# A change to a kernel

A Trainium2 kernel in Tile. Each change is traced through the code before it is run; then its result is given, and at the end why.

## The inputs

From the reference program:

~~~python
D_MODEL = 1024
BATCH = 1
SEQ = 512
DEPTH = 2
N_EVEN = (DEPTH + 1) // 2
N_ODD = DEPTH // 2
NORM_EPS = 1e-6
SSD_HEAD_DIM = 64
SSD_HEADS = 16
SSD_GROUPS = 2
SSD_HEADS_PER_GROUP = SSD_HEADS // SSD_GROUPS
SSD_STATE = 128
SSD_CHUNK = 128
CONV_WIDTH = 4
D_SSM = SSD_HEADS * SSD_HEAD_DIM
CONV_DIM = D_SSM + 2 * SSD_GROUPS * SSD_STATE
GLA_HEADS = 4
GLA_KEY_DIM = D_MODEL // 2
GLA_VAL_DIM = D_MODEL
GLA_HEAD_K = GLA_KEY_DIM // GLA_HEADS
GLA_HEAD_V = GLA_VAL_DIM // GLA_HEADS
GLA_GATE_RANK = 16
GLA_GATE_NORM = 16.0
GLA_CHUNK = 64
IN_SIZES = (D_SSM, CONV_DIM, SSD_HEADS, GLA_KEY_DIM, GLA_KEY_DIM, GLA_VAL_DIM, GLA_VAL_DIM, GLA_GATE_RANK)
IN_COLS = sum(IN_SIZES)
MIX_WIDTH = D_SSM + GLA_VAL_DIM
MLA_HEADS = 16
MLA_NOPE = 64
MLA_ROPE = 32
MLA_V = 64
MLA_Q_RANK = 384
MLA_KV_RANK = 256
ROPE_THETA = 10000.0
ATTN_BLOCK = 128
FFN_HIDDEN = -(-(8 * D_MODEL) // (3 * 256)) * 256
kernel_name = 'hybrid_ssd_gla_mla_trunk'
~~~

The reference program's inputs, by name, type and shape:

~~~text
x: float32 [1, 512, 1024]
mix_norm_even: float32 [1, 1024]
w_in_even: float32 [1, 1024, 5664]
conv_w: float32 [1, 4, 1536]
conv_b: float32 [1, 1536]
dt_bias: float32 [1, 16]
a_log: float32 [1, 16]
d_skip: float32 [1, 16]
ssd_norm: float32 [1, 1024]
gla_gk_w2: float32 [1, 16, 512]
gla_gk_b: float32 [1, 512]
gla_norm: float32 [1, 256]
w_out_even: float32 [1, 2048, 1024]
mix_norm_odd: float32 [1, 1024]
w_dqkv: float32 [1, 1024, 672]
q_lora_norm: float32 [1, 384]
w_uq: float32 [1, 384, 1536]
kv_lora_norm: float32 [1, 256]
w_ukv: float32 [1, 256, 2048]
q_nope_norm: float32 [1, 64]
q_rope_norm: float32 [1, 32]
k_nope_norm: float32 [1, 64]
k_rope_norm: float32 [1, 32]
w_o_mla: float32 [1, 1024, 1024]
ffn_norm: float32 [2, 1024]
w_gate: float32 [2, 1024, 2816]
w_up: float32 [2, 1024, 2816]
w_down: float32 [2, 2816, 1024]
~~~

## The kernel

This version passes the check below.

~~~python
from contextlib import ExitStack
import concourse.bass as bass
import concourse.tile as tile
from concourse import mybir
from concourse.masks import make_identity
from concourse._compat import with_exitstack
F32 = mybir.dt.float32
F32R = mybir.dt.float32r
I32 = mybir.dt.int32
AF = mybir.ActivationFunctionType
ALU = mybir.AluOpType
AX = mybir.AxisListType
PSUM = bass.MemoryType.PSUM
DRAM = bass.MemoryType.DRAM
P = 128
T = 512
D = 1024
KD = 8
HID = 2816
KH = HID // P
EPS = 1e-6
AHEAD = 100
VALUES = (2, 3, 6, 7)
SC, PT = 6, 4
NACC = 3
PROJ = (0, 2)
R0F = 6
PV = {}
_n = 0
for _name, _cols in (
    ("n_even", 8), ("n_odd", 8), ("n_ffn", 16), ("ssd_norm", 8), ("gla_norm", 2),
    ("conv_w", 48), ("conv_b", 12), ("d_skip", 8), ("gk_b", 4), ("q_lora", 3),
    ("kv_lora", 2), ("q_gain", 1), ("k_gain", 1),
):
    PV[_name] = _n
    _n += _cols
NPV = _n
@with_exitstack
def kernel_body(ctx: ExitStack, tc: tile.TileContext, A, yT, stop=99):
    nc = tc.nc
    V, S, G, E = nc.vector, nc.scalar, nc.gpsimd, nc.tensor
    const = ctx.enter_context(tc.tile_pool(name="const", bufs=1))
    res = ctx.enter_context(tc.tile_pool(name="res", bufs=1))
    wp = ctx.enter_context(tc.tile_pool(name="wp", bufs=3))
    pacc = ctx.enter_context(tc.tile_pool(name="pacc", bufs=NACC, space=PSUM))
    dpool = ctx.enter_context(tc.tile_pool(name="dpool", bufs=1, space=DRAM))
    cnt = [0]
    def nm(s):
        cnt[0] += 1
        return f"{s}_{cnt[0]}"
    def acc():
        return pacc.tile([P, T], F32, tag="acc", name=nm("acc"))
    phase = {}
    def open_phase(**tags):
        if phase:
            phase["pool"].__exit__(None, None, None)
        phase["pool"] = tc.tile_pool(name=nm("pph"), bufs=1, space=PSUM)
        phase["p"] = phase["pool"].__enter__()
        phase["tags"] = tags
    def aux(tag="st"):
        while isinstance(phase["tags"][tag], str):
            tag = phase["tags"][tag]
        return phase["p"].tile([P, T], F32, tag=tag, name=nm(tag), bufs=phase["tags"][tag])
    X = []
    for c in range(KD):
        t = res.tile([P, T], F32, tag=f"x{c}", name=f"x{c}")
        nc.sync.dma_start(t, A["xT"][c * P:(c + 1) * P, :])
        X.append(t)
    pv = const.tile([P, NPV], F32, name="pv")
    nc.scalar.dma_start(pv, A["pv"])
    def col(name, i=0, lo=0, hi=P):
        j = PV[name] + i
        return pv[lo:hi, j:j + 1]
    ident = const.tile([P, P], F32, name="ident")
    make_identity(nc, ident)
    ones = const.tile([P, 32], F32, name="ones")
    G.memset(ones, 1.0)
    sel = const.tile([P, 4, P], F32, name="sel")
    G.memset(sel, 0.0)
    for j in range(4):
        G.memset(sel[32 * j:32 * j + 1, j, :], 1.0)
    tri = const.tile([P, P], F32, name="tri")
    G.memset(tri, 1.0)
    G.affine_select(out=tri, in_=tri, compare_op=ALU.is_ge, fill=0.0, base=0,
                    pattern=[[1, P]], channel_multiplier=-1)
    tri_i = const.tile([P, P], I32, name="tri_i")
    G.memset(tri_i, 1)
    G.affine_select(out=tri_i, in_=tri_i, compare_op=ALU.is_ge, fill=0, base=0,
                    pattern=[[1, P]], channel_multiplier=-1)
    def split(raw_ap, th, tl, bufs, pool):
        hi = pool.tile([P, T], F32R, tag=th, name=nm(th), bufs=bufs)
        lo = pool.tile([P, T], F32R, tag=tl, name=nm(tl), bufs=bufs)
        S.copy(hi, raw_ap)
        V.tensor_tensor(lo, raw_ap, hi.bitcast(F32), ALU.subtract)
        return hi, lo
    def weight(src, kc, m):
        with tc.high_priority(offset=AHEAD):
            return weight_now(src, kc, m)
    def weight_now(src, kc, m):
        raw = wp.tile([P, KD * P], F32, tag="wraw", name=nm("wraw"), bufs=2)
        r = raw[:, :kc * m]
        nc.sync.dma_start(r.rearrange("p (k m) -> p k m", k=kc), src)
        hi = wp.tile([P, KD * P], F32R, tag="whi", name=nm("whi"))
        lo = wp.tile([P, KD * P], F32R, tag="wlo", name=nm("wlo"))
        S.copy(hi[:, :kc * m], r)
        V.tensor_tensor(lo[:, :kc * m], r, hi.bitcast(F32)[:, :kc * m], ALU.subtract)
        return (hi[:, :kc * m].rearrange("p (k m) -> p k m", k=kc),
                lo[:, :kc * m].rearrange("p (k m) -> p k m", k=kc))
    def mm3(out, ah, al, bh, bl, first, last):
        E.matmul(out, ah, bh, start=first, stop=False)
        E.matmul(out, ah, bl, start=False, stop=False)
        E.matmul(out, al, bh, start=False, stop=last)
    def dense(ps, w, xs):
        n = len(xs)
        for k, (xh, xl) in enumerate(xs):
            mm3(ps, w[0][:, k, :], w[1][:, k, :], xh, xl, k == 0, k == n - 1)
    def rsqrt(pool, m, shape, tag, ytag=""):
        h = pool.tile(shape, I32, tag=tag + "i", name=nm(tag + "i"), bufs=1)
        y = pool.tile(shape, F32, tag=tag + ytag + "y", name=nm(tag + "y"), bufs=1)
        t = pool.tile(shape, F32, tag=tag + "t", name=nm(tag + "t"), bufs=1)
        V.tensor_scalar(h, m.bitcast(I32), 1, None, ALU.logical_shift_right)
        V.tensor_scalar(y.bitcast(I32), h, -1.0, float(0x5F3759DF), ALU.mult, ALU.add)
        for _ in range(3):
            V.tensor_tensor(t, y, y, ALU.mult)
            V.scalar_tensor_tensor(t, m, -0.5, t, ALU.mult, ALU.mult)
            V.scalar_tensor_tensor(y, t, 1.5, y, ALU.add, ALU.mult)
        return y
    def rstd(ssq, n, pool, tag):
        ps = aux()
        for c in range(4):
            E.matmul(ps[32 * c:32 * c + 32, :P], ones, ssq[:, c * P:(c + 1) * P],
                     start=True, stop=True)
        m = const.tile([P, P], F32, tag="rs_m", name=nm("rs_m"))
        V.tensor_scalar(m, ps[:, :P], 1.0 / n, EPS, ALU.mult, ALU.add)
        y = rsqrt(const, m, [P, P], "rs")
        pb = aux()
        for c in range(4):
            E.matmul(pb[:, c * P:(c + 1) * P], sel[:, c, :], y, start=True, stop=True)
        R = pool.tile([P, T], F32, tag=tag, name=nm(tag), bufs=1)
        S.copy(R, pb)
        return R
    class Norm:
        def __init__(self, gain, off, pool=res):
            self.gain, self.off, self.pool = gain, off, pool
            self.parts = []
            self.ssq = None
        def add(self, c):
            x = X[c]
            hi = self.pool.tile([P, T], F32R, tag=f"xh{c}", name=nm("xh"))
            lo = self.pool.tile([P, T], F32R, tag=f"xl{c}", name=nm("xl"))
            g = col(self.gain, self.off + c)
            S.activation(hi, x, AF.Copy, scale=g)
            V.scalar_tensor_tensor(lo, x, g, hi.bitcast(F32), ALU.mult, ALU.subtract)
            self.parts.append((hi, lo))
            sq = res.tile([P, T], F32, tag="sq", name=nm("sq"), bufs=2)
            S.activation(sq, x, AF.Square)
            if self.ssq is None:
                self.ssq = sq
            else:
                V.tensor_tensor(sq, self.ssq, sq, ALU.add)
                self.ssq = sq
        def done(self):
            self.R = rstd(self.ssq, D, res, "R")
            return self.R
    def tok_scalar(R):
        ps = aux()
        for c in range(4):
            E.transpose(ps[:, c * P:(c + 1) * P], R[:, c * P:(c + 1) * P], ident)
        r = const.tile([P, 4], F32, tag="rtok", name=nm("rtok"))
        V.tensor_copy(r, ps.rearrange("p (c x) -> p c x", c=4)[:, :, 0])
        return r
    def gate(pool, tag, ps, R, bufs):
        h = pool.tile([P, T], F32, tag="cva", name=nm(tag + "h"), bufs=2)
        V.scalar_tensor_tensor(h, ps, 0.5, R, ALU.mult, ALU.mult)
        t = pool.tile([P, T], F32, tag="cvt", name=nm(tag + "t"), bufs=2)
        S.activation(t, h, AF.Tanh)
        g = pool.tile([P, T], F32, tag=tag, name=nm(tag), bufs=bufs)
        V.scalar_tensor_tensor(g, t, 1.0, h, ALU.add, ALU.mult)
        return g
    open_phase(st=1, a1=1, a2=2)
    nrm = Norm("n_even", 0)
    for c in range(KD):
        nrm.add(c)
    R = nrm.done()
    xp = nrm.parts
    def out_round(r, parts, nxt=None):
        for m2 in range(4):
            w = weight(A["w_out"][r, m2], 4, 256)
            for j in range(2):
                m = 2 * m2 + j
                ps = acc()
                dense(ps, (w[0][:, :, j * P:(j + 1) * P], w[1][:, :, j * P:(j + 1) * P]), parts)
                V.tensor_tensor(X[m], X[m], ps, ALU.add)
                if nxt is not None:
                    nxt.add(m)
    ffn_norm = Norm("n_ffn", 0)
    mixp = tc.tile_pool(name="mixp", bufs=8)
    mix = mixp.__enter__()
    def to_parts(src):
        return split(src, "mxh", "mxl", 5, mix)
    with tc.tile_pool(name="gkp", bufs=1) as gkp:
        rtok = tok_scalar(R)
        w = weight(A["w_dtgk"], KD, 48)
        ps = acc()
        dense(ps[:48], w, xp)
        dg = gkp.tile([48, T], F32, name="dg")
        V.tensor_tensor(dg, ps[:48], R[:48], ALU.mult)
        dtb = gkp.tile([P, 16], F32, name="dtb")
        nc.scalar.dma_start(dtb, A["dt_bias"].partition_broadcast(P))
        alog = gkp.tile([P, 16], F32, name="alog")
        nc.scalar.dma_start(alog, A["a_log"].partition_broadcast(P))
        ps = aux()
        for c in range(4):
            E.transpose(ps[:, 16 * c:16 * c + 16], dg[0:16, c * P:(c + 1) * P], ident[0:16, 0:16])
        dr = gkp.tile([P, 4, 16], F32, name="dr")
        V.tensor_tensor(dr, ps[:, :64].rearrange("p (c h) -> p c h", c=4),
                        dtb.unsqueeze(1).to_broadcast([P, 4, 16]), ALU.add)
        da = gkp.tile([P, 4, 16], F32, name="da")
        S.activation(da, dr, AF.Abs)
        S.activation(da, da, AF.Exp, scale=-1.0)
        db = gkp.tile([P, 4, 16], F32, name="db")
        V.tensor_scalar(db, da, 2.0, None, ALU.add)
        V.reciprocal(db, db)
        V.tensor_tensor(da, da, db, ALU.mult)
        V.tensor_tensor(db, da, da, ALU.mult)
        dp = gkp.tile([P, 4, 16], F32, name="dp")
        V.tensor_scalar(dp, db, 1.0 / 15, None, ALU.mult)
        for n in (13, 11, 9, 7, 5, 3):
            V.scalar_tensor_tensor(dp, dp, 1.0 / n, db, ALU.add, ALU.mult)
        V.scalar_tensor_tensor(dp, dp, 1.0, da, ALU.add, ALU.mult)
        V.tensor_scalar(dr, dr, 0.0, None, ALU.max)
        dt = gkp.tile([P, 4, 16], F32, name="dt")
        V.scalar_tensor_tensor(dt, dp, 2.0, dr, ALU.mult, ALU.add)
        av = gkp.tile([P, 16], F32, name="av")
        S.activation(av, alog, AF.Exp)
        at = gkp.tile([P, 4, 16], F32, name="at")
        V.scalar_tensor_tensor(at, dt, -1.0, av.unsqueeze(1).to_broadcast([P, 4, 16]),
                               ALU.mult, ALU.mult)
        ps = aux()
        for c in range(4):
            E.matmul(ps[:16, c * P:(c + 1) * P], at[:, c, :], tri, start=True, stop=True)
        acf = gkp.tile([16, T], F32, name="acf")
        V.tensor_copy(acf, ps[:16])
        acd = dpool.tile([16, T], F32, name="acd")
        nc.sync.dma_start(acd, acf)
        ps = aux()
        for c in range(4):
            E.transpose(ps[:, 16 * c:16 * c + 16], acf[:, c * P:(c + 1) * P], ident[0:16, 0:16])
        act = gkp.tile([P, 4, 16], F32, name="act")
        V.tensor_copy(act, ps[:, :64].rearrange("p (c h) -> p c h", c=4))
        with tc.tile_pool(name="ssd", bufs=2) as sp:
            cw = sp.tile([P, 60], F32, name="cw", bufs=1)
            j = PV["conv_w"]
            V.tensor_scalar(cw, pv[:, j:j + 60], 0.5, None, ALU.mult)
            def conv(i, tag, bufs):
                w = weight(A["w_xbc"][i], KD, P)
                ps = acc()
                dense(ps, w, xp)
                xpad = sp.tile([P, T + 3], F32, tag="xpad", name=nm("xpad"))
                G.memset(xpad[:, 0:3], 0.0)
                V.tensor_tensor(xpad[:, 3:], ps, R, ALU.mult)
                a = sp.tile([P, T], F32, tag="cva", name=nm("cva"))
                S.activation(a, xpad[:, 3:], AF.Identity, bias=cw[:, 48 + i:49 + i],
                             scale=cw[:, 36 + i:37 + i])
                for k in range(3):
                    V.scalar_tensor_tensor(a, xpad[:, k:k + T], cw[:, 12 * k + i:12 * k + i + 1], a,
                                           ALU.mult, ALU.add)
                t = sp.tile([P, T], F32, tag="cvt", name=nm("cvt"))
                S.activation(t, a, AF.Tanh)
                o = sp.tile([P, T], F32, tag=tag, name=nm(tag), bufs=bufs)
                V.scalar_tensor_tensor(o, t, 1.0, a, ALU.add, ALU.mult)
                return o
            def group(g):
                bT = conv(8 + g, "bT", 1)
                cT = conv(10 + g, "cT", 2)
                ps = aux("a1")
                for c in range(4):
                    E.matmul(ps[:, c * P:(c + 1) * P], bT[:, c * P:(c + 1) * P],
                             cT[:, c * P:(c + 1) * P], start=True, stop=True)
                cb = sp.tile([P, 4, P], F32, tag="cb", name=nm("cb"), bufs=1)
                V.tensor_tensor(cb, ps.rearrange("p (c l) -> p c l", c=4),
                                tri.unsqueeze(1).to_broadcast([P, 4, P]), ALU.mult)
                ps = aux("a1")
                for c in range(3):
                    E.transpose(ps[:, c * P:(c + 1) * P], bT[:, c * P:(c + 1) * P], ident)
                btok = sp.tile([P, 3, P], F32, tag="btok", name=nm("btok"), bufs=1)
                S.copy(btok, ps[:, :3 * P].rearrange("p (c l) -> p c l", c=3))
                return cb, cT, btok
            def z_gate(f):
                w = weight(A["w_z"][f], KD, P)
                ps = acc()
                dense(ps, w, xp)
                return gate(sp, "z", ps, R, 2)
            def core(f, xs, zg, cb, cT, btok):
                acb = sp.tile([P, 2, T], F32, tag="acb", name=nm("acb"))
                nc.sync.dma_start(acb, acd[2 * f:2 * f + 2, :].partition_broadcast(P))
                last = acb.rearrange("p h (c l) -> p c h l", c=4)[:, :, :, P - 1]
                te = sp.tile([P, 3, 2], F32, tag="te", name=nm("te"))
                V.tensor_tensor(te, last[:, 0:3, :], act[:, 0:3, 2 * f:2 * f + 2], ALU.subtract)
                S.activation(te, te, AF.Exp)
                cd = sp.tile([P, 2, 2], F32, tag="cd", name=nm("cd"))
                S.activation(cd, last[:, 1:3, :], AF.Exp)
                mt = sp.tile([P, 2, 4, P], F32, tag="mt", name=nm("mt"))
                for h in range(2):
                    for c in range(4):
                        S.activation(mt[:, h, c, :], acb[:, h, c * P:(c + 1) * P], AF.Relu, scale=-1.0,
                                     bias=act[:, c, 2 * f + h:2 * f + h + 1])
                S.activation(mt, mt, AF.Exp, scale=-1.0)
                for h in range(2):
                    V.tensor_tensor(mt[:, h], mt[:, h], cb, ALU.mult)
                ea = sp.tile([P, 3 * P], F32, tag="ea", name=nm("ea"))
                for h in range(2):
                    S.activation(ea[64 * h:64 * h + 64, :], acb[64 * h:64 * h + 64, h, P:], AF.Exp)
                ps = aux("a1")
                for c in range(4):
                    E.transpose(ps[:, c * P:(c + 1) * P], xs[:, c * P:(c + 1) * P], ident)
                xdt = sp.tile([P, 4, 2, 64], F32, tag="xdt", name=nm("xdt"))
                V.tensor_tensor(xdt, ps.rearrange("p (c h e) -> p c h e", c=4, h=2),
                                dt[:, :, 2 * f:2 * f + 2].unsqueeze(3).to_broadcast([P, 4, 2, 64]),
                                ALU.mult)
                xde = sp.tile([P, 3, 2, 64], F32, tag="xde", name=nm("xde"), bufs=1)
                V.tensor_tensor(xde, xdt[:, 0:3], te.unsqueeze(3).to_broadcast([P, 3, 2, 64]),
                                ALU.mult)
                pst = aux("a2")
                for c in range(3):
                    E.matmul(pst[:, c * P:(c + 1) * P], btok[:, c, :],
                             xde[:, c].rearrange("p h e -> p (h e)"), start=True, stop=True)
                hs = sp.tile([P, 3, P], F32, tag="hs", name=nm("hs"), bufs=1)
                S.copy(hs[:, 0, :], pst[:, 0:P])
                for c in (1, 2):
                    for h in range(2):
                        V.scalar_tensor_tensor(hs[:, c, 64 * h:64 * h + 64],
                                               hs[:, c - 1, 64 * h:64 * h + 64],
                                               cd[:, c - 1, h:h + 1],
                                               pst[:, c * P + 64 * h:c * P + 64 * h + 64],
                                               ALU.mult, ALU.add)
                pd = aux("a2")
                for c in range(4):
                    for h in range(2):
                        E.matmul(pd[64 * h:64 * h + 64, c * P:(c + 1) * P], xdt[:, c, h, :],
                                 mt[:, h, c, :], start=True, stop=True)
                po = aux("a2")
                for c in range(3):
                    E.matmul(po[:, c * P:(c + 1) * P], hs[:, c, :], cT[:, (c + 1) * P:(c + 2) * P],
                             start=True, stop=True)
                y = sp.tile([P, T], F32, tag="y", name=nm("y"), bufs=5)
                V.scalar_tensor_tensor(y, xs, col("d_skip", f), pd, ALU.mult, ALU.add)
                V.tensor_tensor(ea, po[:, :3 * P], ea, ALU.mult)
                V.tensor_tensor(y[:, P:], y[:, P:], ea, ALU.add)
                V.tensor_tensor(y, y, zg, ALU.mult)
                return y
            def group_norm(g, ys, ssq):
                Rg = rstd(ssq, 512, sp, "Rg")
                parts = []
                for j, y in enumerate(ys):
                    V.scalar_tensor_tensor(y, y, col("ssd_norm", 4 * g + j), Rg, ALU.mult, ALU.mult)
                    parts.append(to_parts(y))
                return parts
            vt = {}
            def values(h):
                wv = [weight(A["w_v"][h, j], 4, 256) for j in range(2)]
                v = gkp.tile([P, 4, 256], F32, name=f"v{h}")
                for i in range(4):
                    ps = acc()
                    for k in range(KD):
                        wh, wl = wv[k // 4]
                        xh, xl = xp[k]
                        mm3(ps[:, :256], xh[:, i * P:(i + 1) * P], xl[:, i * P:(i + 1) * P],
                            wh[:, k % 4, :], wl[:, k % 4, :], k == 0, k == KD - 1)
                    S.activation(v[:, i, :], ps[:, :256], AF.Copy, scale=rtok[:, i:i + 1])
                vt[h] = v
            rounds = []
            for f in range(8):
                g = f // 4
                if f % 4 == 0:
                    bc = group(g)
                    ys, ssq = [], None
                xs = conv(f, "xs", 3)
                zg = z_gate(f)
                if f == R0F:
                    out_round(0, rounds[0])
                if f in VALUES:
                    values(VALUES.index(f))
                y = core(f, xs, zg, *bc)
                ys.append(y)
                sq = res.tile([P, T], F32, tag="sq", name=nm("ysq"), bufs=2)
                S.activation(sq, y, AF.Square)
                if ssq is not None:
                    V.tensor_tensor(sq, ssq, sq, ALU.add)
                ssq = sq
                if f % 4 == 3:
                    rounds.append(group_norm(g, ys, ssq))
        with tc.tile_pool(name="gla", bufs=2) as gp:
            rmask = gp.tile([P, T], F32, name="rmask", bufs=1)
            G.memset(rmask, 1.0)
            G.memset(rmask.rearrange("p (c j) -> p c j", c=8)[:, :, 0:1], 0.0)
            w2 = gp.tile([48, T], F32, name="w2", bufs=1)
            nc.scalar.dma_start(w2[32:48, :], A["gk_w2"])
            ga = gp.tile([P, 4, T], F32, name="ga", bufs=1)
            gm = gp.tile([P, 4, T], F32, name="gm", bufs=1)
            for h in range(4):
                ps = aux()
                E.matmul(ps, w2[32:48, h * P:(h + 1) * P], dg[32:48, :], start=True, stop=True)
                S.activation(ga[:, h, :], ps, AF.Abs, bias=col("gk_b", h))
                V.tensor_scalar(gm[:, h, :], ps, col("gk_b", h), 0.0, ALU.add, ALU.min)
            S.activation(ga, ga, AF.Exp, scale=-1.0)
            S.activation(ga, ga, AF.Ln, bias=1.0)
            V.tensor_tensor(gm, gm, ga, ALU.subtract)
            for h in range(4):
                V.tensor_tensor_scan(gm[:, h, :], rmask, gm[:, h, :], 0.0, ALU.mult, ALU.add)
            gcum = gm
            scb = []
            for j in range(2):
                t = gp.tile([P, 4, P], F32, name=f"sc{j}", bufs=1)
                G.memset(t, 0.0)
                scb.append(t)
            def inner(h, after_dense=None):
                v = vt[h]
                gc = gcum[:, h, :]
                gc8 = gc.rearrange("p (c j) -> p c j", c=8)
                el = gp.tile([P, 8], F32, tag="el", name=nm("el"))
                S.activation(el, gc8[:, :, 63], AF.Exp, scale=1.0 / 16)
                el2 = el.rearrange("p (r two) -> p r two", two=2)
                w = weight(A["w_q"][h], KD, P)
                ps = acc()
                dense(ps, w, xp)
                e1 = gp.tile([P, T], F32, tag="e1", name=nm("e1"))
                S.activation(e1, gc, AF.Exp, scale=1.0 / 16)
                qd = gp.tile([P, T], F32, tag="qd", name=nm("qd"))
                V.scalar_tensor_tensor(qd, ps, P ** -0.5, R, ALU.mult, ALU.mult)
                V.tensor_tensor(qd, qd, e1, ALU.mult)
                qp = gp.tile([P, 4, 2, 64], F32, tag="qp", name=nm("qp"))
                qd4 = qd.rearrange("p (r two j) -> p r two j", r=4, two=2)
                S.copy(qp[:, :, 0, :], qd4[:, :, 0, :])
                V.tensor_tensor(qp[:, :, 1, :], qd4[:, :, 1, :],
                                el2[:, :, 0:1].to_broadcast([P, 4, 64]), ALU.mult)
                w = weight(A["w_k"][h], KD, P)
                ps = acc()
                dense(ps, w, xp)
                kr = gp.tile([P, T], F32, tag="kr", name=nm("kr"))
                V.tensor_tensor(kr, ps, R, ALU.mult)
                e2 = gp.tile([P, T], F32, tag="e1", name=nm("e1"))
                S.activation(e2, gc, AF.Exp, scale=-1.0 / 16)
                ki = gp.tile([P, T], F32, tag="ki", name=nm("ki"))
                V.tensor_tensor(ki, kr, e2, ALU.mult)
                e3 = gp.tile([P, T], F32, tag="e1", name=nm("e3"))
                V.tensor_tensor(e3.rearrange("p (c j) -> p c j", c=8),
                                gc8[:, :, 63:64].to_broadcast([P, 8, 64]), gc8, ALU.subtract)
                S.activation(e3, e3, AF.Exp, scale=1.0 / 16)
                ke = kr
                V.tensor_tensor(ke, kr, e3, ALU.mult)
                kp = gp.tile([P, 4, 2, 64], F32, tag="kp", name=nm("kp"))
                ke4 = ke.rearrange("p (r two j) -> p r two j", r=4, two=2)
                V.tensor_tensor(kp[:, :, 0, :], ke4[:, :, 0, :],
                                el2[:, :, 1:2].to_broadcast([P, 4, 64]), ALU.mult)
                S.copy(kp[:, :, 1, :], ke4[:, :, 1, :])
                if after_dense is not None:
                    after_dense()
                ps = aux("a1")
                for r in range(4):
                    a, b, d = r * P, r * P + 64, r * P + P
                    E.matmul(ps[0:64, a:b], ki[:, a:b], qd[:, a:b], start=True, stop=True)
                    E.matmul(ps[64:P, b:d], ki[:, b:d], qd[:, b:d], start=True, stop=True)
                    E.matmul(ps[0:64, b:d], ke[:, a:b], qd[:, b:d], start=True, stop=True)
                sc = scb[h % 2]
                ps4 = ps.rearrange("p (r q) -> p r q", r=4)
                V.copy_predicated(sc[0:64], tri_i[0:64].unsqueeze(1).to_broadcast([64, 4, P]), ps4[0:64])
                V.copy_predicated(sc[64:P, :, 64:P],
                                  tri_i[64:P, 64:P].unsqueeze(1).to_broadcast([64, 4, 64]),
                                  ps4[64:P, :, 64:P])
                ps = aux("a1")
                for r in range(3):
                    E.transpose(ps[:, r * P:(r + 1) * P], kp[:, r].rearrange("p two j -> p (two j)"), ident)
                kt = gp.tile([P, 3, P], F32, tag="kt", name=nm("kt"), bufs=1)
                S.copy(kt, ps[:, :3 * P].rearrange("p (r d) -> p r d", r=3))
                ed = gp.tile([P, 4], F32, tag="ed", name=nm("ed"))
                V.tensor_tensor(ed, el2[:, :, 0], el2[:, :, 1], ALU.mult)
                st = gp.tile([P, 3, 256], F32, tag="st", name=nm("st"), bufs=1)
                for r in range(3):
                    ps = aux("a2")
                    E.matmul(ps[:, :256], kt[:, r, :], v[:, r, :], start=True, stop=True)
                    if r == 0:
                        S.copy(st[:, 0, :], ps[:, :256])
                    else:
                        V.scalar_tensor_tensor(st[:, r, :], st[:, r - 1, :], ed[:, r:r + 1], ps[:, :256],
                                               ALU.mult, ALU.add)
                os, ssq = [], None
                for e in range(2):
                    ps = aux("a2")
                    for r in range(4):
                        o = ps[:, r * P:(r + 1) * P]
                        E.matmul(o, v[:, r, e * P:(e + 1) * P], sc[:, r, :], start=True, stop=(r == 0))
                        if r:
                            E.matmul(o, st[:, r - 1, e * P:(e + 1) * P],
                                     qp[:, r].rearrange("p two j -> p (two j)"), start=False, stop=True)
                    o = gp.tile([P, T], F32, tag="o", name=nm("o"), bufs=4)
                    S.copy(o, ps)
                    os.append(o)
                    sq = res.tile([P, T], F32, tag="sq", name=nm("osq"), bufs=2)
                    S.activation(sq, o, AF.Square)
                    if e:
                        V.tensor_tensor(sq, sq, ssq, ALU.add)
                    ssq = sq
                Ro = rstd(ssq, 256, gp, "Ro")
                for e in range(2):
                    V.scalar_tensor_tensor(os[e], os[e], col("gla_norm", e), Ro, ALU.mult, ALU.mult)
                return os
            def outer(h, os):
                parts = []
                for e in range(2):
                    w = weight(A["w_g"][2 * h + e], KD, P)
                    ps = acc()
                    dense(ps, w, xp)
                    gg = gate(gp, "g", ps, R, 1)
                    V.tensor_tensor(os[e], os[e], gg, ALU.mult)
                    parts.append(to_parts(os[e]))
                return parts
            o0 = inner(0, lambda: out_round(1, rounds[1]))
            o1 = inner(1)
            p01 = outer(0, o0)
            o2 = inner(2)
            p01 += outer(1, o1)
            o3 = inner(3)
            p23 = outer(2, o2)
            out_round(2, p01)
            p23 += outer(3, o3)
            out_round(3, p23, ffn_norm)
    mixp.__exit__(None, None, None)
    def ffn(layer, norm, nxt, held):
        open_phase(st=1)
        R = norm.done()
        xp = norm.parts
        with tc.tile_pool(name="ffn", bufs=2) as fp:
            hid = []
            for c in range(KH):
                w = weight(A["w_gate"][layer, c], KD, P)
                pg = acc()
                dense(pg, w, xp)
                w = weight(A["w_up"][layer, c], KD, P)
                pu = acc()
                dense(pu, w, xp)
                g = fp.tile([P, T], F32, tag="fg", name=nm("fg"))
                V.tensor_tensor(g, pg, R, ALU.mult)
                S.activation(g, g, AF.Silu)
                u = fp.tile([P, T], F32, tag="fu", name=nm("fu"))
                V.tensor_tensor(u, pu, R, ALU.mult)
                V.tensor_tensor(u, u, g, ALU.mult)
                if c < held:
                    hid.append(split(u, f"xh{c}", f"xl{c}", 1, res))
                else:
                    hid.append(split(u, "fhh", "fhl", KH - held, fp))
            for m in range(KD):
                ps = acc()
                k0 = 0
                for j, n in enumerate((8, 8, 6)):
                    w = weight(A["w_down"][layer, m][:, k0:k0 + n, :], n, P)
                    for k in range(n):
                        mm3(ps, w[0][:, k, :], w[1][:, k, :], *hid[k0 + k], k0 + k == 0, k0 + k == KH - 1)
                    k0 += n
                V.tensor_tensor(X[m], X[m], ps, ALU.add)
                if nxt is not None:
                    nxt.add(m)
                else:
                    nc.sync.dma_start(yT[m * P:(m + 1) * P, :], X[m])
    mla_norm = Norm("n_odd", 0)
    ffn(0, ffn_norm, mla_norm if stop > 1 else None, 0)
    if stop <= 1:
        phase["pool"].__exit__(None, None, None)
        return
    open_phase(sco=2, ptr=2, po=1, st="sco")
    R = mla_norm.done()
    xp = mla_norm.parts
    with tc.tile_pool(name="mla", bufs=2) as mp, tc.tile_pool(name="mla1", bufs=1) as m1:
        r1 = tok_scalar(R)
        tabs = []
        for who in ("q", "k"):
            gr = m1.tile([P, 32], F32, name="gr" + who)
            nc.scalar.dma_start(gr, A[who + "_rope_norm"].partition_broadcast(P))
            cs = m1.tile([P, 2, 4, 32], F32, name="cs" + who)
            nc.scalar.dma_start(cs, A["rope"])
            V.tensor_tensor(cs[:, 0], cs[:, 0], gr.unsqueeze(1).to_broadcast([P, 4, 32]), ALU.mult)
            V.tensor_tensor(cs[:, 1, :, 0:16], cs[:, 1, :, 0:16],
                            gr[:, 16:32].unsqueeze(1).to_broadcast([P, 4, 16]), ALU.mult)
            V.tensor_tensor(cs[:, 1, :, 16:32], cs[:, 1, :, 16:32],
                            gr[:, 0:16].unsqueeze(1).to_broadcast([P, 4, 16]), ALU.mult)
            tabs.append(cs)
        am = m1.tile([P, T], F32, name="am")
        G.memset(am, 0.0)
        G.affine_select(out=am[:, 3 * P:], in_=am[:, 3 * P:], compare_op=ALU.is_ge, fill=-1e30, base=0,
                        pattern=[[-1, P]], channel_multiplier=1)
        w = weight(A["w_kr"], KD, 32)
        ps = acc()
        dense(ps[:32], w, xp)
        krr = m1.tile([32, T], F32, name="krr")
        V.tensor_copy(krr, ps[:32])
        lora, cf = {}, {}
        for who, n0, n in (("q", 0, 3), ("kv", 3, 2)):
            lora[who], ssq = [], None
            for c in range(n):
                w = weight(A["w_dqkv"][n0 + c], KD, P)
                ps = acc()
                dense(ps, w, xp)
                hi = m1.tile([P, T], F32R, name=nm("lh"))
                lo = m1.tile([P, T], F32R, name=nm("ll"))
                g = col(who + "_lora", c)
                S.activation(hi, ps, AF.Copy, scale=g)
                V.scalar_tensor_tensor(lo, ps, g, hi.bitcast(F32), ALU.mult, ALU.subtract)
                lora[who].append((hi, lo))
                sq = mp.tile([P, T], F32, tag="lsq", name=nm("lsq"))
                S.activation(sq, ps, AF.Square)
                if ssq is not None:
                    V.tensor_tensor(sq, sq, ssq, ALU.add)
                ssq = sq
            ps = aux()
            for i in range(4):
                E.matmul(ps[:, i:i + 1], ssq[:, i * P:(i + 1) * P], ones[:, 0:1], start=True, stop=True)
            lm = m1.tile([P, 4], F32, tag="lm", name=nm("lm"))
            V.scalar_tensor_tensor(lm, ps[:, 0:4], 1.0 / (n * P), r1, ALU.mult, ALU.mult)
            V.tensor_tensor(lm, lm, r1, ALU.mult)
            V.tensor_scalar(lm, lm, EPS, None, ALU.add)
            f = rsqrt(m1, lm, [P, 4], "lr", who)
            V.tensor_tensor(f, f, r1, ALU.mult)
            cf[who] = f
        def rope(dst, src, tab, shape):
            h = shape[2]
            ra = tab[:, 0].unsqueeze(2).to_broadcast(shape)
            rb = tab[:, 1].unsqueeze(2).to_broadcast(shape)
            t = mp.tile(shape, F32, tag=f"rt{h}", name=nm("rt"), bufs=1)
            V.tensor_tensor(t[:, :, :, 0:16], src[:, :, :, 16:32], rb[:, :, :, 0:16], ALU.mult)
            V.tensor_tensor(t[:, :, :, 16:32], src[:, :, :, 0:16], rb[:, :, :, 16:32], ALU.mult)
            V.tensor_tensor(dst, src, ra, ALU.mult)
            V.tensor_tensor(dst, dst, t, ALU.add)
        ps = aux()
        for i in range(4):
            E.transpose(ps[:, 32 * i:32 * i + 32], krr[:, i * P:(i + 1) * P], ident[0:32, 0:32])
        kt = m1.tile([P, 4, 1, 32], F32, name="krtok")
        V.tensor_tensor(kt[:, :, 0, :], ps[:, :P].rearrange("p (i r) -> p i r", i=4),
                        r1.unsqueeze(2).to_broadcast([P, 4, 32]), ALU.mult)
        ksq = m1.tile([P, 4, 32], F32, name="krsq")
        V.tensor_tensor(ksq, kt[:, :, 0, :], kt[:, :, 0, :], ALU.mult)
        km = m1.tile([P, 4], F32, tag="lm", name="krm")
        V.tensor_reduce(km, ksq, AX.X, ALU.add)
        V.tensor_scalar(km, km, 1.0 / 32, EPS, ALU.mult, ALU.add)
        kf = rsqrt(m1, km, [P, 4], "lr", "kr")
        V.tensor_tensor(kt[:, :, 0, :], kt[:, :, 0, :], kf.unsqueeze(2).to_broadcast([P, 4, 32]), ALU.mult)
        kro = m1.tile([P, 4, 1, 32], F32, name="kro")
        rope(kro, kt, tabs[1], [P, 4, 1, 32])
        ps = aux()
        for i in range(4):
            E.transpose(ps[0:32, i * P:(i + 1) * P], kro[:, i, 0, :], ident)
        NK = 6
        kT = []
        for j in range(NK):
            t = m1.tile([96, T], F32, name=f"kT{j}")
            if j == 0:
                S.copy(t[64:96, :], ps[0:32, :])
            else:
                G.tensor_copy(t[64:96, :], kT[0][64:96, :])
            kT.append(t)
        scale = 96 ** -0.5
        oparts = []
        def project(g):
            qs = mp.tile([P, 4, 4, 96], F32, tag="qs", name=nm("qs"))
            wqs = [weight(A["w_uq"][g, :, k0:k0 + n], n, 384) for k0, n in ((0, 2), (2, 1))]
            for i in range(4):
                ps = acc()
                for k in range(3):
                    lh, ll = lora["q"][k]
                    wh, wl = wqs[k // 2]
                    mm3(ps[:, :384], lh[:, i * P:(i + 1) * P], ll[:, i * P:(i + 1) * P],
                        wh[:, k % 2, :], wl[:, k % 2, :], k == 0, k == 2)
                S.activation(qs[:, i].rearrange("p h d -> p (h d)"), ps[:, :384], AF.Copy,
                             scale=cf["q"][:, i:i + 1])
            wkv = weight(A["w_ukv"][g], 2, 512)
            ks = mp.tile([P, 4, 4, 64], F32, tag="ks", name=nm("ks"))
            v = mp.tile([P, 4, 4, 64], F32, tag="v", name=nm("v"), bufs=3)
            for i in range(4):
                ps = acc()
                for k in range(2):
                    lh, ll = lora["kv"][k]
                    mm3(ps, lh[:, i * P:(i + 1) * P], ll[:, i * P:(i + 1) * P],
                        wkv[0][:, k, :], wkv[1][:, k, :], k == 0, k == 1)
                p3 = ps.rearrange("p (w h d) -> p w h d", w=2, h=4)
                S.activation(ks[:, i], p3[:, 0], AF.Copy, scale=cf["kv"][:, i:i + 1])
                V.tensor_scalar(v[:, i], p3[:, 1], cf["kv"][:, i:i + 1], None, ALU.mult)
            sq = mp.tile([P, 16, 96], F32, tag="sq", name=nm("sq"), bufs=1)
            st = mp.tile([P, 3, 16], F32, tag="st", name=nm("st"))
            S.activation(sq, qs.rearrange("p i h d -> p (i h) d"), AF.Square)
            V.tensor_reduce(st[:, 0], sq[:, :, 0:64], AX.X, ALU.add)
            V.tensor_reduce(st[:, 1], sq[:, :, 64:96], AX.X, ALU.add)
            S.activation(sq[:, :, 0:64], ks.rearrange("p i h d -> p (i h) d"), AF.Square)
            V.tensor_reduce(st[:, 2], sq[:, :, 0:64], AX.X, ALU.add)
            for j, n in enumerate((64, 32, 64)):
                V.tensor_scalar(st[:, j], st[:, j], 1.0 / n, EPS, ALU.mult, ALU.add)
            rf = rsqrt(mp, st, [P, 3, 16], "hr")
            q2 = qs.rearrange("p i h d -> p (i h) d")
            V.tensor_tensor(q2[:, :, 0:64], q2[:, :, 0:64],
                            rf[:, 0].unsqueeze(2).to_broadcast([P, 16, 64]), ALU.mult)
            rr = mp.tile([P, 16, 32], F32, tag="rr", name=nm("rr"), bufs=1)
            V.tensor_tensor(rr, q2[:, :, 64:96],
                            rf[:, 1].unsqueeze(2).to_broadcast([P, 16, 32]), ALU.mult)
            rope(qs[:, :, :, 64:96], rr.rearrange("p (i h) d -> p i h d", i=4), tabs[0], [P, 4, 4, 32])
            k2 = ks.rearrange("p i h d -> p (i h) d")
            V.tensor_tensor(k2, k2, rf[:, 2].unsqueeze(2).to_broadcast([P, 16, 64]), ALU.mult)
            return qs, ks, v
        def prepare(g, hp, qs, ks, v):
            ps = acc()
            for i in range(4):
                E.transpose(ps[:, i * P:(i + 1) * P],
                            ks[:, i, 2 * hp:2 * hp + 2, :].rearrange("p h d -> p (h d)"), ident)
            kts, qts = [], []
            for j in range(2):
                t = kT[(4 * g + 2 * hp + j) % NK]
                kts.append(t)
                if j == 0:
                    S.activation(t[0:64, :], ps[0:64, :], AF.Copy, scale=col("k_gain", 0, 0, 64))
                else:
                    V.tensor_scalar(t[0:64, :], ps[64:P, :], col("k_gain", 0, 64, P), None, ALU.mult)
            for j in range(2):
                ps = acc()
                for i in range(4):
                    E.transpose(ps[0:96, i * P:(i + 1) * P], qs[:, i, 2 * hp + j, :], ident)
                qT = mp.tile([96, T], F32, tag="qT", name=nm("qT"), bufs=4)
                S.activation(qT, ps[0:96, :], AF.Copy, scale=col("q_gain", 0, 0, 96))
                qts.append(qT)
            return kts, qts
        def attend(g, hp, v, kts, qts):
            po = aux("po")
            for b in range(4):
                n = (b + 1) * P
                pts = []
                for j in range(2):
                    ps = aux("sco")
                    E.matmul(ps[:, :n], qts[j][:, b * P:(b + 1) * P], kts[j][:, :n], start=True, stop=True)
                    sc = mp.tile([P, T], F32, tag="sc", name=nm("sc"), bufs=SC)
                    mx = mp.tile([P, 2], F32, tag="mx", name=nm("mx"), bufs=SC)
                    V.tensor_tensor_reduce(sc[:, :n], ps[:, :n], am[:, T - n:], -scale, 3e38,
                                           ALU.add, ALU.min, mx[:, 0:1])
                    S.activation(sc[:, :n], sc[:, :n], AF.Exp, bias=mx[:, 0:1], scale=-1.0,
                                 accum_out=mx[:, 1:2])
                    V.reciprocal(mx[:, 1:2], mx[:, 1:2])
                    V.tensor_scalar(sc[:, :n], sc[:, :n], mx[:, 1:2], None, ALU.mult)
                    ps = aux("ptr")
                    for kb in range(b + 1):
                        E.transpose(ps[:, kb * P:(kb + 1) * P], sc[:, kb * P:(kb + 1) * P], ident)
                    pt = mp.tile([P, T], F32, tag="pt", name=nm("pt"), bufs=PT)
                    if True:
                        S.copy(pt[:, :n], ps[:, :n])
                    else:
                        V.tensor_copy(pt[:, :n], ps[:, :n])
                    pts.append(pt)
                for kb in range(b + 1):
                    for j in range(2):
                        E.matmul(po[64 * j:64 * j + 64, b * P:(b + 1) * P], v[:, kb, 2 * hp + j, :],
                                 pts[j][:, kb * P:(kb + 1) * P], start=(kb == 0), stop=(kb == b))
            c = 2 * g + hp
            oparts.append(split(po, f"xh{c}", f"xl{c}", 1, res))
        def o_round(r, nxt=None):
            for m2 in range(4):
                w = weight(A["w_o"][r, m2], 4, 256)
                for j in range(2):
                    m = 2 * m2 + j
                    ps = acc()
                    dense(ps, (w[0][:, :, j * P:(j + 1) * P], w[1][:, :, j * P:(j + 1) * P]),
                          oparts[4 * r:4 * r + 4])
                    V.tensor_tensor(X[m], X[m], ps, ALU.add)
                    if nxt is not None:
                        nxt.add(m)
        pr = {0: project(0), 1: project(1)}
        ready = prepare(0, 0, *pr[0])
        for p in range(8):
            g, hp = divmod(p, 2)
            cur = ready
            if p < 7:
                ready = prepare((p + 1) // 2, (p + 1) % 2, *pr[(p + 1) // 2])
            attend(g, hp, pr[g][2], *cur)
            if p in PROJ:
                pr[2 + PROJ.index(p)] = project(2 + PROJ.index(p))
            if p == 3:
                o_round(0)
    with tc.tile_pool(name="xw2", bufs=1) as xw2:
        ffn_norm = Norm("n_ffn", 8, xw2)
        o_round(1, ffn_norm)
        ffn(1, ffn_norm, None, KD)
    phase["pool"].__exit__(None, None, None)
def _layout(inp):
    import numpy as np
    f = np.float32
    i = {k: np.asarray(v) for k, v in inp.items()}
    def pieces(w, kc, m):
        return np.ascontiguousarray(w.reshape(kc, P, -1, m).transpose(2, 1, 0, 3))
    a = {"xT": np.ascontiguousarray(i["x"][0].T)}
    win = i["w_in_even"][0]
    z, xbc, dt, q, k, v, g, gk = np.split(win, np.cumsum([1024, 1536, 16, 512, 512, 1024, 1024]), axis=1)
    a["w_z"] = pieces(z, KD, P)
    a["w_xbc"] = pieces(xbc, KD, P)
    a["w_dtgk"] = pieces(np.concatenate([dt, np.zeros((D, 16), f), gk], axis=1), KD, 48)[0]
    a["w_q"] = pieces(q, KD, P)
    a["w_k"] = pieces(k, KD, P)
    a["w_v"] = np.ascontiguousarray(v.reshape(2, 4, P, 4, 256).transpose(3, 0, 2, 1, 4))
    a["w_g"] = pieces(g, KD, P)
    a["w_out"] = np.ascontiguousarray(i["w_out_even"][0].reshape(4, 4, P, 4, 256).transpose(0, 3, 2, 1, 4))
    a["w_gate"] = np.stack([pieces(w, KD, P) for w in i["w_gate"]])
    a["w_up"] = np.stack([pieces(w, KD, P) for w in i["w_up"]])
    a["w_down"] = np.stack([pieces(w, KH, P) for w in i["w_down"]])
    wd = i["w_dqkv"][0]
    a["w_dqkv"] = pieces(wd[:, :640], KD, P)
    a["w_kr"] = pieces(wd[:, 640:], KD, 32)[0]
    a["w_uq"] = pieces(i["w_uq"][0], 3, 384)
    a["w_ukv"] = np.ascontiguousarray(
        i["w_ukv"][0].reshape(2, P, 4, 4, 2, 64).transpose(2, 1, 0, 4, 3, 5).reshape(4, P, 2, 512))
    a["w_o"] = np.ascontiguousarray(i["w_o_mla"][0].reshape(2, 4, P, 4, 256).transpose(0, 3, 2, 1, 4))
    def cols(vec):
        return vec.reshape(-1, P).T
    one = np.ones(32, f)
    qg = np.concatenate([i["q_nope_norm"][0], one, one])
    kg = np.concatenate([i["k_nope_norm"][0], i["k_nope_norm"][0]])
    pv = [
        cols(i["mix_norm_even"][0]), cols(i["mix_norm_odd"][0]), cols(i["ffn_norm"][0]), cols(i["ffn_norm"][1]),
        cols(i["ssd_norm"][0]), cols(i["gla_norm"][0]),
        *[cols(i["conv_w"][0][t]) for t in range(4)], cols(i["conv_b"][0]),
        cols(np.repeat(i["d_skip"][0], 64)), cols(i["gla_gk_b"][0]), cols(i["q_lora_norm"][0]),
        cols(i["kv_lora_norm"][0]), cols(qg), cols(kg),
    ]
    a["pv"] = np.ascontiguousarray(np.concatenate(pv, axis=1))
    for n, s in (("dt_bias", "dt_bias"), ("a_log", "a_log"), ("q_rope_norm", "q_rope_norm"),
                 ("k_rope_norm", "k_rope_norm")):
        a[n] = np.ascontiguousarray(i[s][0])
    a["gk_w2"] = np.ascontiguousarray(i["gla_gk_w2"][0])
    inv = (f(1.0) / np.power(f(10000.0), np.arange(0, 32, 2, dtype=f) / f(32))).astype(f)
    ang = np.arange(T, dtype=f)[:, None] * inv[None, :]
    c, s = np.cos(ang), np.sin(ang)
    tab = np.stack([np.concatenate([c, c], 1), np.concatenate([-s, s], 1)])
    a["rope"] = np.ascontiguousarray(tab.reshape(2, 4, P, 32).transpose(2, 0, 1, 3).astype(f))
    return a
def kernel(**inputs):
    import numpy as _np
    import concourse.bacc as _bacc
    import concourse.tile as _tile
    from concourse.bass_utils import run_bass_kernel_spmd as _run
    laid = _layout(inputs)
    nc = _bacc.Bacc("TRN2", target_bir_lowering=False, num_devices=1)
    arrays, args = {}, {}
    for name, a in laid.items():
        arrays[f"in_{name}_dram"] = a
        args[name] = nc.dram_tensor(f"in_{name}_dram", a.shape, mybir.dt.from_np(a.dtype), kind="ExternalInput").ap()
    out = nc.dram_tensor("out_0_dram", (D, T), F32, kind="ExternalOutput").ap()
    with _tile.TileContext(nc) as tc:
        kernel_body(tc, args, out)
    r = _run(nc, [arrays], core_ids=[0])
    y = r.results[0]["out_0_dram"]
    return _np.ascontiguousarray(y.T)[None]
~~~

## The check

Each version is built for the chip and then run in the instruction-level simulator with its race detector on. The run must end, and the outputs must be finite and agree with the reference within bounds. A version can fail by a data race, a semaphore race, a deadlock, NaN or inf, wrong values, a read of memory that it has not written, or a refusal by the build. The simulator fills memory that was never written with NaN and refuses most reads of bytes that still belong to an earlier tile. Tile gives a tile its slot at its first write; tiles of one tag take their slots in the order in which the code first writes them, while other ready work may be reordered; a deadlock over slots is found when the kernel is built.

## Change 1, to the kernel above

~~~diff
--- before.py
+++ after.py
@@ -20,11 +20,11 @@
 KH = HID // P
 EPS = 1e-6
 AHEAD = 100
-VALUES = (2, 3, 6, 7)
+VALUES = (2, 3, 7)
 SC, PT = 6, 4
 NACC = 3
 PROJ = (0, 2)
-R0F = 6
+R0F = 7
 PV = {}
 _n = 0
 for _name, _cols in (
@@ -73,6 +73,8 @@
         return pv[lo:hi, j:j + 1]
     ident = const.tile([P, P], F32, name="ident")
     make_identity(nc, ident)
+    stack = const.tile([P, 32], F32, name="stack")
+    V.tensor_reduce(stack, ident.rearrange("p (j i) -> p i j", j=4), AX.X, ALU.add)
     ones = const.tile([P, 32], F32, name="ones")
     G.memset(ones, 1.0)
     sel = const.tile([P, 4, P], F32, name="sel")
@@ -114,6 +116,12 @@
         n = len(xs)
         for k, (xh, xl) in enumerate(xs):
             mm3(ps, w[0][:, k, :], w[1][:, k, :], xh, xl, k == 0, k == n - 1)
+    def dense32(ps, w, xs):
+        for k0 in (0, 4):
+            for i, (a, b) in enumerate(((0, 0), (0, 1), (1, 0))):
+                for j in range(4):
+                    E.matmul(ps[32 * j:32 * j + 32], w[a][:, k0 + j, :], xs[k0 + j][b],
+                             start=(k0 == 0 and i == 0), stop=(k0 == 4 and i == 2))
     def rsqrt(pool, m, shape, tag, ytag=""):
         h = pool.tile(shape, I32, tag=tag + "i", name=nm(tag + "i"), bufs=1)
         y = pool.tile(shape, F32, tag=tag + ytag + "y", name=nm(tag + "y"), bufs=1)
@@ -200,18 +208,19 @@
         return split(src, "mxh", "mxl", 5, mix)
     with tc.tile_pool(name="gkp", bufs=1) as gkp:
         rtok = tok_scalar(R)
-        w = weight(A["w_dtgk"], KD, 48)
+        w = weight(A["w_dtgk"], KD, 32)
         ps = acc()
-        dense(ps[:48], w, xp)
-        dg = gkp.tile([48, T], F32, name="dg")
-        V.tensor_tensor(dg, ps[:48], R[:48], ALU.mult)
+        dense32(ps, w, xp)
+        dg = gkp.tile([P, T], F32, name="dg")
+        V.tensor_tensor(dg, ps, R, ALU.mult)
         dtb = gkp.tile([P, 16], F32, name="dtb")
         nc.scalar.dma_start(dtb, A["dt_bias"].partition_broadcast(P))
         alog = gkp.tile([P, 16], F32, name="alog")
         nc.scalar.dma_start(alog, A["a_log"].partition_broadcast(P))
         ps = aux()
         for c in range(4):
-            E.transpose(ps[:, 16 * c:16 * c + 16], dg[0:16, c * P:(c + 1) * P], ident[0:16, 0:16])
+            E.matmul(ps[:, 16 * c:16 * c + 16], dg[:, c * P:(c + 1) * P], stack[:, 0:16],
+                     start=True, stop=True)
         dr = gkp.tile([P, 4, 16], F32, name="dr")
         V.tensor_tensor(dr, ps[:, :64].rearrange("p (c h) -> p c h", c=4),
                         dtb.unsqueeze(1).to_broadcast([P, 4, 16]), ALU.add)
@@ -390,17 +399,18 @@
                 ssq = sq
                 if f % 4 == 3:
                     rounds.append(group_norm(g, ys, ssq))
+            values(3)
         with tc.tile_pool(name="gla", bufs=2) as gp:
             rmask = gp.tile([P, T], F32, name="rmask", bufs=1)
             G.memset(rmask, 1.0)
             G.memset(rmask.rearrange("p (c j) -> p c j", c=8)[:, :, 0:1], 0.0)
-            w2 = gp.tile([48, T], F32, name="w2", bufs=1)
-            nc.scalar.dma_start(w2[32:48, :], A["gk_w2"])
+            w2 = gp.tile([P, T], F32, name="w2", bufs=1)
+            nc.scalar.dma_start(w2, A["gk_w2"])
             ga = gp.tile([P, 4, T], F32, name="ga", bufs=1)
             gm = gp.tile([P, 4, T], F32, name="gm", bufs=1)
             for h in range(4):
                 ps = aux()
-                E.matmul(ps, w2[32:48, h * P:(h + 1) * P], dg[32:48, :], start=True, stop=True)
+                E.matmul(ps, w2[:, h * P:(h + 1) * P], dg, start=True, stop=True)
                 S.activation(ga[:, h, :], ps, AF.Abs, bias=col("gk_b", h))
                 V.tensor_scalar(gm[:, h, :], ps, col("gk_b", h), 0.0, ALU.add, ALU.min)
             S.activation(ga, ga, AF.Exp, scale=-1.0)
@@ -590,9 +600,9 @@
                         pattern=[[-1, P]], channel_multiplier=1)
         w = weight(A["w_kr"], KD, 32)
         ps = acc()
-        dense(ps[:32], w, xp)
-        krr = m1.tile([32, T], F32, name="krr")
-        V.tensor_copy(krr, ps[:32])
+        dense32(ps, w, xp)
+        krr = mp.tile([P, T], F32, tag="lsq", name="krr")
+        V.tensor_copy(krr, ps)
         lora, cf = {}, {}
         for who, n0, n in (("q", 0, 3), ("kv", 3, 2)):
             lora[who], ssq = [], None
@@ -632,7 +642,7 @@
             V.tensor_tensor(dst, dst, t, ALU.add)
         ps = aux()
         for i in range(4):
-            E.transpose(ps[:, 32 * i:32 * i + 32], krr[:, i * P:(i + 1) * P], ident[0:32, 0:32])
+            E.matmul(ps[:, 32 * i:32 * i + 32], krr[:, i * P:(i + 1) * P], stack, start=True, stop=True)
         kt = m1.tile([P, 4, 1, 32], F32, name="krtok")
         V.tensor_tensor(kt[:, :, 0, :], ps[:, :P].rearrange("p (i r) -> p i r", i=4),
                         r1.unsqueeze(2).to_broadcast([P, 4, 32]), ALU.mult)
@@ -794,7 +804,7 @@
     z, xbc, dt, q, k, v, g, gk = np.split(win, np.cumsum([1024, 1536, 16, 512, 512, 1024, 1024]), axis=1)
     a["w_z"] = pieces(z, KD, P)
     a["w_xbc"] = pieces(xbc, KD, P)
-    a["w_dtgk"] = pieces(np.concatenate([dt, np.zeros((D, 16), f), gk], axis=1), KD, 48)[0]
+    a["w_dtgk"] = pieces(np.concatenate([dt, gk], axis=1), KD, 32)[0]
     a["w_q"] = pieces(q, KD, P)
     a["w_k"] = pieces(k, KD, P)
     a["w_v"] = np.ascontiguousarray(v.reshape(2, 4, P, 4, 256).transpose(3, 0, 2, 1, 4))
@@ -826,7 +836,8 @@
     for n, s in (("dt_bias", "dt_bias"), ("a_log", "a_log"), ("q_rope_norm", "q_rope_norm"),
                  ("k_rope_norm", "k_rope_norm")):
         a[n] = np.ascontiguousarray(i[s][0])
-    a["gk_w2"] = np.ascontiguousarray(i["gla_gk_w2"][0])
+    w2 = i["gla_gk_w2"][0]
+    a["gk_w2"] = np.ascontiguousarray(np.concatenate([np.zeros_like(w2), w2] * 4))
     inv = (f(1.0) / np.power(f(10000.0), np.arange(0, 32, 2, dtype=f) / f(32))).astype(f)
     ang = np.arange(T, dtype=f)[:, None] * inv[None, :]
     c, s = np.cos(ang), np.sin(ang)
~~~

### Trace

1. Hunks in order.
 - Constants: `VALUES = (2, 3, 7)`, `R0F = 7`. Touches when `values` and `out_round(0)` are issued, so tags `whi`, `wlo`, `wraw`, `acc`, `mxh`, `mxl`.
 - `stack`: const tile [128, 32], written by one `V.tensor_reduce` of `ident`.
 - `dense32`: 24 F32R matmuls into four 32-partition quadrants of one PSUM bank.
 - `w_dtgk`: 32 columns instead of 48; `dg` becomes [128, 512]; the four transposes become matmuls against `stack[:, 0:16]`.
 - `values(3)` after the `f` loop. `w2` becomes [128, 512], full-K matmul with `dg`.
 - `krr`: from `m1`, [32, 512], own tag, to `mp`, [128, 512], tag `"lsq"`; its transposes become matmuls with `stack`.
 - `_layout`: `w_dtgk` concatenates dt and gk; `gk_w2` is stacked to 128 rows.

2. Does `VALUES` still make every head? f=2 gives index 0, f=3 index 1, f=7 index 2, then `values(3)` directly. `vt[0..3]` exist before `inner` reads `v = vt[h]`. `v3` lives in `gkp`, which encloses the gla block. All four are covered.

3. Does `R0F = 7` starve tag `mxh` (5 slots)? `group_norm` at f=3 writes 4 pairs. `out_round(0, rounds[0])` at f=7 comes after `z_gate` and before `core`; the next `to_parts` is in `group_norm` at f=7, after it. The fifth pair takes the free slot and the others wait on reads earlier in the code. The matmuls need only `acc` banks and weights, each issued before. No cycle.

4. `stack`: `"p (j i) -> p i j"` with j=4 gives i=32, input [128, 32, 4], reduced over the innermost axis to [128, 32]. stack[p, i] = sum over j of ident[p, 32j+i], which is 1 when p mod 32 = i. Row 0: i=0. Row 37: i=5. Row 127: i=31. It is SBUF to SBUF, F32, on VectorE. `make_identity` writes the whole of `ident` earlier. Sound.

5. `dense32` arithmetic. k0=0, i=0: j=0..3 write partitions 0-31, 32-63, 64-95, 96-127 with chunks k=0..3, `start=True`. i=1 uses hi×lo, i=2 lo×hi. k0=4 adds chunks 4..7; `stop` comes at i=2. Quadrant j holds the partial for k=j and k=j+4, and the four quadrants sum to the full product. Does one `start` clear another quadrant's bits? The Trainium skill's PSUM page says the first matmul of a group clears its bank only over the quadrants written, so quadrant j's start leaves 0..j-1 alone. All use K=128, so no two row tiles share the bank. Each quadrant gets exactly one start.

6. Is an F32R matmul whose output starts at partition 32, 64 or 96 legal? Earlier F32R outputs all begin at partition 0; the offset ones (`rstd`, `pd`) are F32. The Trainium skill's PSUM page remarks that float32r matmuls force the column-group mask to all four groups, which sits uneasily with an offset column tile. It states no refusal. This remains an open risk of a build refusal, not a proven one.

7. dt/gk use. `dg = ps * R`: `R` has the same row on all 128 partitions, so scaling the partials is right. The matmul `dg[:, c*P:(c+1)*P]` against `stack[:, 0:16]` yields [128 tokens, 16], summing rows h, 32+h, 64+h, 96+h: the dt heads. For gk, each group of 32 rows of `gk_w2` is 16 zero rows then 16 rows of `w2`; dg rows 16-31 of each quadrant are gk partials. `np.concatenate([zeros, w2] * 4)` has 128 rows × 512, matching `w2`. Full DMA, all rows written. Correct values, F32 with F32.

8. `krr` in tag `"lsq"`. How many slots does it have? `mp` is opened with `bufs=2`, and `sq = mp.tile([P, T], F32, tag="lsq", name=nm("lsq"))` gives no `bufs`. So two slots, now shared by `krr` and five `lsq` tiles.
 First write order: krr, q0, q1, q2, kv0, kv1.
 - `V.tensor_copy(krr, ps)`: krr takes slot 0.
 - q, c=0: `S.activation(sq, ps, AF.Square)`: q0 takes slot 1. `ssq = q0`.
 - q, c=1: the Square needs a slot for q1. Slot 1 holds q0, whose last read is `V.tensor_tensor(sq, sq, ssq, ALU.add)`, which needs q1 written first. Slot 0 holds krr.

9. Can krr be released early by reordering? Its last reads are `E.matmul(ps[:, 32 * i:32 * i + 32], krr[:, i * P:(i + 1) * P], stack, ...)`, placed after the whole lora loop. Their inputs, `krr` and `stack`, are ready, so the question is whether the scheduler may hoist them. Their destination is `ps = aux()`, tag `st`, mapped by `open_phase(sco=2, ptr=2, po=1, st="sco")` to `sco`. Tiles of one tag get their first write in code order. In tag `sco` the order is: the `tok_scalar` tile, the q statistics tile, the kv statistics tile, then krr's tile.
 The q statistics tile is first written by `E.matmul(ps[:, i:i + 1], ssq[:, i * P:(i + 1) * P], ones[:, 0:1], ...)`, where `ssq` is q2 after both adds. q2 follows q1 in tag `lsq`.
 So: q1 waits for krr's slot; krr waits for its matmuls; those wait for the q statistics tile's turn in `sco`; that waits for q2, which waits for q1. The cycle is closed on every schedule.

10. Is there any other escape, such as the add freeing q0 before q1? No: for c=1 the add has q1 as input and output and q0 as second input. In the earlier arrangement two slots were exactly enough for this chain, one old and one new; a third live tile exceeds them. Freed `sco` banks do not help, since order, not count, blocks.

11. Remaining places. `kt` reads `ps[:, :P]`, four blocks of 32 columns, all written. `w_kr` already has 32 columns, so `dense32` slices match. The space growth is small: `stack` adds 128 bytes per partition, and the m1 tile of 2 KiB goes away. `weight(A["w_dtgk"], KD, 32)` matches the [128, 8, 32] host layout.

12. Weighing. The arithmetic of the partial sums is sound. The slot cycle in steps 8 and 9 is certain and is found while the kernel is built. The only thing that could come earlier is a refusal of the offset F32R outputs at instruction creation, for which no stated rule exists. The forecast is a deadlock over tag `lsq`, krr held against q1.

Verdict before the run: it deadlocks (chance of passing: 4 in 100).

### Result

The version deadlocked.

~~~text
DeadlockException: Deadlock detected!
Tile lsq_1119_6392 (needed by I-6393, InstActivation from kernel.py::620) is waiting for a slot of tag 'lsq' of pool 'mla' (bufs=2); all of that tag's slots are held by krr_6318, lsq_1112_6355.
Tile acc_1142_6500 (needed by I-6501, InstMatmult from kernel.py::112) is waiting for a slot of tag 'acc' of pool 'pacc' (bufs=3); all of that tag's slots are held by acc_1116_6363, acc_1123_6401, acc_1135_6463.
Tile whi_1169_6665 (needed by I-6667, InstTensorCopy from kernel.py::107) is waiting for a slot of tag 'whi' of pool 'wp' (bufs=3); all of that tag's slots are held by whi_1140_6496, whi_1159_6609, whi_1162_6615.
Tile wraw_1188_6747 (needed by I-6748, InstDMACopy from kernel.py::104) is waiting for a slot of tag 'wraw' of pool 'wp' (bufs=2); all of that tag's slots are held by wraw_1168_6663, wraw_1185_6741.
If the tiles on a line above must be live at the same time, raise bufs= for their tag or give some of them another tag.
  line 859, in kernel: with _tile.TileContext(nc) as tc:
~~~

## Trying a fix

Steps 8 and 9 found it: `lsq_1119_6392` is q1, `krr_6318` holds one of the two slots and `lsq_1112_6355` is q0. The acc, whi and wraw lines follow. `krr` needs a slot outside `lsq`; tag `sc` is [P, T] and idle until `attend`.

~~~diff
--- before.py
+++ after.py
@@ -602,5 +602,5 @@
         ps = acc()
         dense32(ps, w, xp)
-        krr = mp.tile([P, T], F32, tag="lsq", name="krr")
+        krr = mp.tile([P, T], F32, tag="sc", name="krr", bufs=SC)
         V.tensor_copy(krr, ps)
         lora, cf = {}, {}
~~~

Tag `lsq` again holds one old and one new tile. `krr` is the first of tag `sc`, and its four matmuls need nothing from `attend`, so its slot returns before the scores need it. No space is added, while a new 2 KiB tile in `m1` would leave very little of about 208 KiB. What remains is the F32R output at partitions 32, 64 and 96, which the build may still refuse, or another fault hidden so far. Chance of passing: 84 in 100.

The patched version was refused by the build.

~~~text
DOES NOT COMPILE: (Matmult: I-215)Source Kernel "kernel:"File "kernel.py",line 123 [INTERNAL_ERROR] [NCC_IXCG864] ISA check failed
 6# 0x0000558C1224E59B in bin/walrus_driver
[cut]
~~~

### A second try, on top of the first

The first fault is gone: the slots resolve, and a refusal that the deadlock hid now shows. Step 6 left it open. The message names a Matmult on line 123; counted from line 112, the first matmul of `mm3`, that is the `E.matmul` of `dense32`. Its ISA check gives no field, so the reason is likely rather than shown. `dense(ps[:32], w, xp)` passed with 32 F32R columns at partition 0; `dense32` adds only output starts at 32, 64 and 96. The Trainium skill's PSUM page says float32r forces all four column groups, which such a tile cannot satisfy. `rstd`, `pd` and `po` write offset tiles in F32 and build. A repair can give both operands as F32 and keep the four quadrants. The one matmul line serves both calls.

~~~diff
--- before.py
+++ after.py
@@ -121,5 +121,5 @@
             for i, (a, b) in enumerate(((0, 0), (0, 1), (1, 0))):
                 for j in range(4):
-                    E.matmul(ps[32 * j:32 * j + 32], w[a][:, k0 + j, :], xs[k0 + j][b],
+                    E.matmul(ps[32 * j:32 * j + 32], w[a][:, k0 + j, :].bitcast(F32), xs[k0 + j][b].bitcast(F32),
                              start=(k0 == 0 and i == 0), stop=(k0 == 4 and i == 2))
     def rsqrt(pool, m, shape, tag, ytag=""):
~~~

The operands keep their bytes, and the hi and lo parts are also F32 values, as the subtractions through `hi.bitcast(F32)` show. The 24 products and their sums stand, and F32 outputs at 32, 64 and 96 already build in `rstd`. `po` also accumulates at partition 64. Slots and space do not change. The risks are `bitcast` on a sliced view of the weights, a form printed only on whole tiles, and a field other than the column mask. Chance of passing: 85 in 100.

The patched version passed the check.

The run confirms that both faults are gone: the `lsq` slots resolve and the F32 `dense32` builds with right values, though the patched version was not run on a chip. The patch cures both and gives up only the F32R form of the `dense32` operands. `krr`, the stacked sums and the four quadrants stay. The message named no field, so that the column groups were what the ISA check refused remains likely, not shown.

## Why change 1 failed

The rule that decides the deadlock is that tiles of one tag are first written in code order; it comes from the stated check. Before the change, `krr = m1.tile([32, T], F32, name="krr")` had a tag of its own, and both `lsq` slots served the running sum.

The second fault is apart from it. The runs show that a matmul of `dense32` is refused at code generation on F32R operands, and that the same line builds on F32 operands. That the output starts at partitions 32, 64 and 96 are what F32R does not allow is the likely reason. Before the change `dense(ps[:48], w, xp)` and `dense(ps[:32], w, xp)` started at partition 0.

On a chip. The build stops while the instructions are being ordered, so no program exists and nothing reaches a chip.

The trace in hindsight. The forecast of a deadlock was right, and steps 8 and 9 decide it.

Step 9 is false in its list: "the order is: the `tok_scalar` tile, the q statistics tile". Two `sco` tiles come before it, `ps` and `pb` of `rstd`, from `mla_norm.done()` after `open_phase`. The cycle is unaffected.

Step 6's doubt about F32R outputs at partitions 32, 64 and 96 was well placed. Step 12 looked for that refusal only "at instruction creation"; it came from code generation, after the ordering that the deadlock stopped. The patched version ran `dense32` on F32 operands for both `dg` and `krr` and passed, so the arithmetic of steps 5 and 7 holds in that form.

To carry over. When a tile moves into a tag that a running sum already rotates through, count the slots with the newcomer live until its last reader, and check whether that reader can move forward past the order of its own output's tag. A deadlock also hides what later build stages refuse, so a doubt about an instruction's form stays open until one of them has run.
